# A change to a kernel

A Trainium2 kernel in raw Bass. Each change is traced through the code before it is run; then its result is given, and at the end why.

## The inputs

From the reference program:

~~~python
D_MODEL = 1024
BATCH = 1
SEQ = 256
DEPTH = 2
N_A_LAYERS = DEPTH // 2
N_B_LAYERS = DEPTH - N_A_LAYERS
N_DENSE = (DEPTH + 1) // 2
N_MOE = DEPTH // 2
CONV_K = 31
N_HEADS = 16
HEAD_DIM = D_MODEL // N_HEADS
MOBA_BLOCK = 256
MOBA_TOPK = 3
Q_CHUNK = 32
D_FF = ((8 * D_MODEL // 3 + 255) // 256) * 256
N_EXPERTS = 8
TOP_K_EXPERTS = 2
D_FF_EXPERT = 7 * D_MODEL // 2
ALPHA = (2.0 * DEPTH) ** 0.25
BETA = (8.0 * DEPTH) ** -0.25
LN_EPS = 1e-5
NEG_INF = -1e30
ADA_INIT = 0.5
DEPTH_2 = 1
CHUNK = 64
N_PREV_CHUNKS = 8
BAND = (N_PREV_CHUNKS + 1) * CHUNK
HEAD_DIM_2 = 64
N_HEADS_ATTN = 8
N_HEADS_RWKV = 8
D_ATTN = N_HEADS_ATTN * HEAD_DIM_2
D_RWKV = N_HEADS_RWKV * HEAD_DIM_2
REL_CLIP = 128
DECAY_LORA = 64
AAA_LORA = 64
MV_LORA = 32
GATE_LORA = 160
N_GROUPS = 4
EXPERTS_PER_GROUP = 8
N_EXPERTS_2 = N_GROUPS * EXPERTS_PER_GROUP
TOP_K_IN_GROUP = 2
D_EXPERT = 256
D_PLE = 256
DEEPNORM_ALPHA = (2 * DEPTH_2) ** 0.25
DEEPNORM_BETA = (8 * DEPTH_2) ** -0.25
Q0 = 0
def setup_inputs(seed=0):
    out = dict(first_inputs(seed))
    for name, value in second_inputs(seed + 1).items():
        if name != "x":
            out[name + "_2"] = value
    return out
def setup_inputs(seed=0):
    import zlib
    import numpy as np
    out = dict(_drawn_inputs(seed))
    spreads = {}
    factors = {'ada_b': 3.056,
     'conv_in_b': 4.486,
     'conv_dw_b': 4.397,
     'conv_norm_b': 5.362,
     'conv_out_b': 3.159,
     'kv_ada_b': 4.901,
     'router_b': 2.863,
     'rel_bias_2': 36.92,
     'decay_up_2': 7.658,
     'aaa_base_2': 6.919,
     'k_k_2': 54.183,
     'k_a_2': 8.0,
     'r_k_2': 3.43,
     'gn_g_2': 29.677,
     'gn_b_2': 38.956,
     'router_grp_bias_2': 8.0,
     'router_exp_bias_2': 21.713,
     'w_branch_attn_2': 2.682}
    for name, (base, spread) in spreads.items():
        noise = np.random.default_rng([zlib.crc32(name.encode()), seed]).standard_normal(out[name].shape)
        drawn = base * np.exp(spread * noise) if base else spread * noise
        out[name] = jnp.asarray(drawn.astype(out[name].dtype))
    for name, factor in factors.items():
        out[name] = (out[name] * factor).astype(out[name].dtype)
    return out
~~~

## The kernel

This version passes the check below. Parts that the changes do not touch are left out, as marked.

~~~python
import math
from contextlib import ExitStack
import concourse.bass as bass
from concourse import mybir
F32 = mybir.dt.float32
F32R = mybir.dt.float32r
I32 = mybir.dt.int32
ALU = mybir.AluOpType
ACT = mybir.ActivationFunctionType
AX = mybir.AxisListType.X
P = 128
UNIT = 2048
PE_BLOCKS = 4
SLOTS = 128
RAW, SPLIT = 6, 3
# ... lines 16 to 18 left out
class Tally:
# ... lines 20 to 23 left out
    def sem(self, name):
        if name not in self.sems:
            self.sems[name] = self.ctx.enter_context(self.nc.semaphore(name.replace(" ", "_")))
        return self.sems[name]
    def mark(self, label, sem, value):
        self.marks[label] = (sem, value)
    def at(self, label):
        if label not in self.marks and not self.known:
            return self.sem("stored"), 1
        sem, value = self.marks.get(label) or self.known[label]
        return self.sem(sem), value
class Engine:
    def __init__(self, tally, eng, name):
        self.t, self.eng, self.name = tally, eng, name
        self.stage = "start"
        self.last = None
    def tick(self, label=None):
        name = f"{self.name} {self.stage}"
        self.t.count[name] = self.t.count.get(name, 0) + 1
        self.last = (name, self.t.count[name])
        if label:
            self.t.mark(label, *self.last)
        return self.t.sem(name)
    def own(self):
        return self.t.sem(self.last[0]), self.last[1]
# ... lines 49 to 61 left out
    at, n = {}, 0
    for name, rows in (("conv_dw_w", 31), ("conv_dw_b", 1), ("conv_norm_g", 1), ("conv_norm_b", 1),
                       ("conv_out_b", 1), ("conv_in_b", 2), ("ada_b", 12), ("kv_ada_b", 2),
                       ("ln_g", 4), ("ln_b", 4), ("ln_in_g_2", 1), ("ln_in_b_2", 1), ("ln_g_2", 3),
                       ("ln_b_2", 3), ("c", 1), ("tok_mix_2", 3), ("decay_base_2", 1),
                       ("aaa_base_2", 1), ("k_k_2", 1), ("k_a_2", 1), ("r_k_2", 1), ("gn_g_2", 1),
                       ("gn_b_2", 1)):
        at[name] = n
        n += rows
    return at, n
def block_pair(nc, A, out, known):
    D, S = 1024, A["x"].shape[1]
    KT, TT = D // P, S // P
# ... lines 75 to 78 left out
    TAPS = A["conv_dw_w"].shape[1]
    PAD = TAPS - 1
# ... lines 81 to 87 left out
    def add(key, w, c0, cols=256, kt=KT, split=True, r0=0):
        src = w[r0:r0 + kt * P, c0:c0 + cols].rearrange("(k p) n -> p k n", p=P)
# ... lines 90 to 137 left out
    m1 = Moe("m1", experts=8, together=1, first=len(units), groups=1, f=A["moe_w2"].shape[2])
# ... lines 139 to 142 left out
    for n in range(m1.N):
        e, c = divmod(n, m1.per)
        for h in range(2):
            for what, c0 in ((0, 512 * c), (2, m1.f + 512 * c)):
                src = w13[e, 512 * h:512 * h + 512, c0:c0 + 512].rearrange("(k p) n -> p k n", p=P)
                moe_src[m1.first + m1.unit(n, what + h)] = [src[:, 2 * i:2 * i + 2, :] for i in range(2)]
            src = w2[e, 512 * c + 256 * h:512 * c + 256 * h + 256, :].rearrange("(k p) n -> p k n", p=P)
# ... lines 150 to 175 left out
    for n in range(m2.N):
        for h in range(2):
# ... lines 178 to 181 left out
            src = A["exp_down_2"][0][2 * n + h].rearrange("(k p) n -> p k n", p=P)
# ... lines 183 to 186 left out
    at_unit = {u[0]: n for n, u in enumerate(units)}
# ... lines 188 to 191 left out
    split_before = [0]
    for u in units:
        split_before.append(split_before[-1] + u[1])
    with ExitStack() as ctx:
        T = Tally(nc, ctx, known)
# ... lines 197 to 199 left out
        ring_raw = sb("ring_raw", [P, RAW, UNIT])
        ring_hi = sb("ring_hi", [P, SPLIT, UNIT], F32R)
        ring_lo = sb("ring_lo", [P, SPLIT, UNIT], F32R)
        bank = [ctx.enter_context(nc.psum_tensor(f"bank{i}", [P, 512], F32)) for i in range(8)]
        xT = sb("xT", [P, KT, S])
        arena = nc.sbuf_base
        Hh, Hl = sb("Hh", [P, KT, S], F32R), sb("Hl", [P, KT, S], F32R)
# ... lines 207 to 212 left out
        tA, tB, tD, scr, tC = (sb(n, [P, KT, S]) for n in ("tA", "tB", "tD", "scr", "tC"))
        xg_hi = nc.alloc_sbuf_tensor_at("xg_hi", [P, 8, KT, P], F32R, offset=arena)
        xg_lo = nc.alloc_sbuf_tensor_at("xg_lo", [P, 8, KT, P], F32R, offset=arena + 4 * 8 * KT * P)
# ... lines 216 to 218 left out
        uT = sb("uT", [P, KT, PAD + S])
        psel = nc.alloc_sbuf_tensor_at("psel", [P, TT, 8 * P], F32R, offset=uT_at)
        gb = sb("gb", [P, KT])
        ident = sb("ident", [P, P])
        means = sb("means", [P, P])
        perm = sb("perm", [P, P])
        mh_at = nc.sbuf_base
# ... lines 226 to 231 stand in the diff
        FOLDS = {"ffnin": (0, 0, 4, 3), "kv": (1, 2, 1, 0), "q": (1, 1, 1, 0), "m1": (2, 1, 4, 3)}
        fold = sb("fold", [P, len(FOLDS), 2, KT])
        alibi = sb("alibi", [P, 3 * P])
        pr = sb("pr", [P, 4, 3 * P])
        prT = sb("prT", [P, 3, 3 * P])
        small = sb("small", [P, 4, 6])
        ones = sb("ones", [P, P])
        before = sb("before", [P, P])
# ... lines 240 to 242 left out
        EM, GM = 32, 4
# ... lines 244 to 253 left out
        rw = sb("rw", [P, KT, EM + GM])
# ... lines 255 to 267 left out
        raw_landed = [ctx.enter_context(nc.semaphore(f"raw_landed{i}")) for i in range(RAW)]
# ... lines 269 to 278 left out
        def landed(e, n):
            e.eng.wait_ge(T.sem(f"raw_landed {n % RAW}"), 32 * (n // RAW + 1))
        GROUPS = {"A": [0, 1, 2, 3], "B": [4, 5], "C": [6, 7], "D": [4, 5, 6, 7],
                  "q0": [0, 1, 2], "q1": [3, 4, 5], "state": [7], "y": [6]}
        def take(pe, job, group="A"):
            i = T.rot.get(group, 0)
            T.rot[group] = i + 1
            b = GROUPS[group][i % len(GROUPS[group])]
            if T.occupant.get(b):
                pe.eng.wait_ge(*T.at("ev " + T.occupant[b]))
            T.occupant[b] = job
            T.banks[job] = b
            return bank[b]
        def ps(job):
            return bank[T.known.get("bank", {}).get(job, 0)]
# ... lines 294 to 296 left out
        def folded(name, kt):
            return [fold[:, list(FOLDS).index(name), i, kt:kt + 1] for i in range(2)]
        def affine_of(name, kt):
            if name in FOLDS:
                return folded(name, kt)
            g, b, i = {"b2": ("ln_in_g_2", "ln_in_b_2", 0), "ple": ("ln_g_2", "ln_b_2", 1),
                       "ln4": ("ln_g", "ln_b", 3), "m2": ("ln_g_2", "ln_b_2", 0), "out": ("ln_g_2", "ln_b_2", 2)}[name]
            return [col(g, kt, i), col(b, kt, i)]
        def col(name, kt, i=0):
# ... lines 306 to 311 stand in the diff
        Q2, K2 = tD[:, 0:4, :], tD[:, 4:8, :]
        V2 = tC[:, 0:4, :].rearrange("p (a k) t -> p a (k t)", a=TT)
        MA = GlF[:, :, :]
        prF, prTF, sF, gF = flat(pr), flat(prT), flat(scr), flat(HlF)
        m_su, m_sl16, m_d16 = (alibi[:, P * i:P * i + P] for i in range(3))
        m_o32, m_o64, m_d64 = prF[:, 1024:1152], prTF[:, 1024:1152], uF[:, 2048:2176]
        four = lambda t: t.rearrange("p (i n) -> p i n", i=4)
        bc4 = lambda m: m.unsqueeze(1).to_broadcast([P, 4, P])
        rt_, kt_, bt_, at_ = tA[:, 0:4, :], tA[:, 4:8, :], tC[:, 4:8, :], tB[:, 4:8, :]
        bonus = tB[:, 0:4, :]
# ... lines 322 to 328 left out
        ZV = ZV1, ZV2[:, :]
# ... lines 330 to 351 left out
        nxt = {"act": 0, "dve": 0}
# ... lines 353 to 366 left out
                                     ACT.Copy).then_inc(T.sem("hi_done"), 1)
        def split_lo(dve, upto):
            while nxt["dve"] <= min(upto, len(units) - 1):
                n = nxt["dve"]
                if units[n][4] is None:
                    break
                nxt["dve"] += 1
                key, split, kt, c, _ = units[n]
                if not split:
                    continue
                i = split_before[n]
                landed(dve, n)
                dve.eng.wait_ge(T.sem("hi_done"), i + 1)
                if i >= SPLIT:
                    dve.eng.wait_ge(T.sem("unit_done"), done_at(after_split(i - SPLIT)))
                nc.vector.tensor_tensor(ring_lo[:, i % SPLIT, 0:kt * c], ring_raw[:, n % RAW, 0:kt * c],
                                        ring_hi[:, i % SPLIT, 0:kt * c].bitcast(F32),
                                        ALU.subtract).then_inc(T.sem("lo_done"), 1)
# ... lines 385 to 469 left out
        def rwkv_pe(pe):
# ... lines 471 to 489 left out
            def tok(a):
                cs = slice(a * P, (a + 1) * P)
# ... lines 492 to 494 left out
            def outer(a, name, l, rr):
                cs = slice(a * P, (a + 1) * P)
# ... lines 497 to 565 left out
            def state_u(c):
# ... lines 567 to 574 left out
                src = Pm if c else ZV[0]
# ... lines 576 to 680 left out
        def lora_act(act):
            run = nc.scalar.activation
            for j in range(2):
                act.eng.wait_ge(*T.at(f"mm zw {j}"))
                for i in range(2):
                    run(wide[:, 2 * j + i, :], ps(f"zw {j}")[:, i * S:(i + 1) * S], ACT.Sigmoid,
                                 bias=col("decay_base_2", 2 * j + i)).then_inc(act.tick(f"ev zw {j}"), 1)
# ... lines 688 to 978 left out
        as_mapped = (1, 0, 3, 2, 5, 4, 7, 6)
# ... lines 980 to 1062 left out
                eng.wait_ge(T.sem("hi_done"), SB + i + 1)
                eng.wait_ge(T.sem("lo_done"), SB + i + 1)
# ... lines 1065 to 1187 left out
                    .then_inc(T.sem("hi_done"), 1)
# ... lines 1189 to 1191 left out
                dve.eng.wait_ge(T.sem("hi_done"), at + 1)
                nc.vector.tensor_tensor(ring_lo[:, at % SPLIT, :], ring_raw[:, n % RAW, :],
                                        ring_hi[:, at % SPLIT, :].bitcast(F32), ALU.subtract).then_inc(T.sem("lo_done"), 1)
# ... lines 1195 to 1274 left out
        def moe_dve(dve, m, z, counted=None):
# ... lines 1276 to 1353 left out
            for hf in range(2):
# ... lines 1355 to 1364 left out
                for j in range(0 if hf else 4):
                    dve.eng.wait_ge(*T.at(f"{nm} tok_hi {j}"))
                    hi_, dst, src = tok_parts(m, j)
# ... lines 1368 to 1420 left out
            def hidden(n):
# ... lines 1422 to 1425 left out
                g, src = n // m.per, bank[value_bank(n)]
                w = 512 if m.G == 1 else 256
                for e in range(512 // w):
                    cs = slice(e * w, (e + 1) * w)
# ... lines 1430 to 1537 left out
        def rest_dve(dve, m, z, again=None):
# ... lines 1539 to 1654 left out
        def softmax_rest(dve, name, heads, bias, lo, hi, between=None, ahead=None):
            tt, ts, stt = nc.vector.tensor_tensor, nc.vector.tensor_scalar, nc.vector.scalar_tensor_tensor
            dve.eng.wait_ge(*T.at("alibi"))
            for i in range(heads + 5):
# ... lines 1659 to 1688 left out
                if i >= 5 and (i - 5) % 2 == 1:
                    k = (i - 5) // 2
                    dve.eng.wait_ge(*T.at(f"hi {name} o {k}"))
                    tt(lo[:, k, :], ps(f"{name} o {k}")[:, 0:S], hi[:, k, :].bitcast(F32),
                                ALU.subtract).then_inc(dve.tick(f"ev {name} o {k}"), 1)
# ... lines 1694 to 1696 left out
        def _(eng):
            sp = Engine(T, eng, "sp")
            def small_load(label, dst, src):
                eng.dma_start(dst, src).then_inc(T.sem(label), 16)
                T.count[label] = T.count.get(label, 0) + 16
                T.mark(label, label, T.count[label])
            def load(n):
                _, _, kt, c, src = units[n]
                dst = view(ring_raw, n % RAW, kt, c)
                half = kt // 2
                for h in range(2):
                    eng.dma_start(dst[:, h * half:(h + 1) * half, :], src[:, h * half:(h + 1) * half, :])\
                       .then_inc(raw_landed[n % RAW], 16)
# ... lines 1710 to 1726 left out
            def rel_bias():
                sp.eng.wait_ge(*T.at("a1 done"))
                n_rel = A["rel_bias_2"].shape[1]
                rb = A["rel_bias_2"]
                back = bass.AP(rb.tensor, rb.offset + n_rel - 1, [[n_rel, HEADS2], [-1, n_rel]])
                with nc.allow_non_contiguous_dma(reason="a small table, read backwards"):
                    small_load("rel landed", rel[:, P - 1:P - 1 + n_rel], back)
            def spread():
                sp.eng.wait_ge(*T.at("m1 done"))
                sp.eng.wait_ge(*T.at("rel ready"))
                for h in range(HEADS2):
                    row = rel[h:h + 1, :]
# ... lines 1739 to 1745 stand in the diff
                sp.eng.wait_ge(*T.at("gu2 cleared"))
                small_load("lora landed", gu2[96:P, :], A["gate_up_2"][0, P:P + 32, :])
            for n, (key, split, kt, c, src) in enumerate(units):
                if n == m1.first + m1.units + 2:
                    rest_sp(sp, m1, m1_w(0), m1_w(1), m1_down)
                if n == m2.first + m2.units + 2:
# ... lines 1752 to 1757 stand in the diff
                if key == ("rw", 6):
                    spread()
                if key == ("rw", 7):
                    lora()
                if key == ("gb", 0):
                    sp.eng.wait_ge(*T.at("m1 done"))
                    small_load("m2 router landed", rw[:, :, 0:32], A["router_exp_2"][0].rearrange("(k p) n -> p k n", p=P))
                    small_load("m2 router landed", rw[:, :, 32:36], A["router_grp_2"][0].rearrange("(k p) n -> p k n", p=P))
                    small_load("m2 router landed", rbias[:, 0:32], A["router_exp_bias_2"].to_broadcast([P, 32]))
                    small_load("m2 router landed", rbias[:, 32:36], A["router_grp_bias_2"].to_broadcast([P, 4]))
                if key == ("pp", 0):
                    sp.eng.wait_ge(*T.at("m2 psel read"))
                    small_load("p landed", p_in, A["p_2"][0, 0].rearrange("(a p) d -> p a d", p=P))
                if key == ("w_out", 0):
                    sp.eng.wait_ge(*T.at("mm yu 1"))
# ... lines 1773 to 1775 left out
                if units[m][1]:
                    sp.eng.wait_ge(T.sem("hi_done"), split_before[m] + 1)
                    sp.eng.wait_ge(T.sem("lo_done"), split_before[m] + 1)
                else:
                    sp.eng.wait_ge(T.sem("unit_done"), done_at(m))
                if src is None:
                    for h in range(2):
# ... lines 1783 to 1786 left out
                        eng.dma_start(dst, part).then_inc(raw_landed[n % RAW], 16)
# ... lines 1788 to 1790 left out
            for a in range(TT):
                sp.eng.wait_ge(*T.at(f"out {a}"))
                eng.dma_start(out[0, a * P:(a + 1) * P, :], y[:, a, :]).then_inc(T.sem("stored"), 16)
            eng.wait_ge(T.sem("stored"), 16 * TT)
        @block.gpsimd
        def _(eng):
            pool = Engine(T, eng, "pool")
            eng.memset(ident[:, :], 0.0).then_inc(pool.tick(), 1)
            pool.eng.wait_ge(*pool.own())
            eng.affine_select(out=ident[:, :], in_=ident[:, :], compare_op=ALU.not_equal, fill=1.0,
                                        base=0, pattern=[[-1, P]], channel_multiplier=1).then_inc(pool.tick("ident"), 1)
            pool.eng.wait_ge(*pool.own())
            eng.tensor_tensor(row_of[:, :], ident[:, 0:64:32], ident[:, 64:P:32], ALU.add).then_inc(pool.tick("row of"), 1)
            eng.memset(scr[:, 0, :], 0.0).then_inc(pool.tick("c padded"), 1)
            eng.memset(tA[:, 0:4, :], 0.0).then_inc(pool.tick("rows cleared"), 1)
# ... lines 1806 to 1811 left out
            eng.memset(means[:, :], 1.0 / D).then_inc(pool.tick("means"), 1)
            eng.memset(eps[:, 0:1], LN_EPS).then_inc(pool.tick(), 1)
            eng.memset(eps[:, 1:2], GN_EPS).then_inc(pool.tick("eps"), 1)
            eng.memset(uT[:, :, 0:PAD], 0.0).then_inc(pool.tick("u padded"), 1)
# ... lines 1816 to 1855 left out
                eng.memset(m, 1.0).then_inc(pool.tick(), 1)
                pool.eng.wait_ge(*pool.own())
                eng.affine_select(out=m, in_=m, compare_op=op, fill=0.0, base=0,
                                            pattern=[[sign, P]], channel_multiplier=-sign).then_inc(pool.tick(), 1)
                keep_blocks(m, n)
            eng.memset(m_d16, 1.0).then_inc(pool.tick(), 1)
            keep_blocks(m_d16, 16)
            for m in (m_su, m_sl16, m_d16):
                stack(m)
            T.mark("chunk masks", *pool.last)
            pool.eng.wait_ge(*T.at("m1 psel read"))
# ... lines 1867 to 1873 stand in the diff
            keep_blocks(m_d64, 64)
            T.mark("head mask", *pool.last)
            pool.eng.wait_ge(*T.at("a2 done"))
            pool.eng.wait_ge(*T.at("Gh b2"))
            for m, n in ((m_o32, 32), (m_o64, 64)):
                eng.memset(m, 1.0).then_inc(pool.tick(), 1)
                keep_blocks(m, n)
            pool.eng.wait_ge(*pool.own())
            eng.tensor_tensor(m_o64, m_o64, m_o32, ALU.subtract).then_inc(pool.tick(), 1)
            pool.eng.wait_ge(*pool.own())
            eng.tensor_tensor(m_o32, m_o32, m_d16, ALU.subtract).then_inc(pool.tick(), 1)
# ... lines 1885 to 1888 left out
        def _(eng):
            pe = Engine(T, eng, "pe")
            mm = nc.tensor.matmul
            def ready(n):
                if units[n][1]:
                    pe.eng.wait_ge(T.sem("hi_done"), split_before[n] + 1)
                    pe.eng.wait_ge(T.sem("lo_done"), split_before[n] + 1)
                else:
                    landed(pe, n)
            def unit_end(ins, n, job=None):
                ins.then_inc(T.sem("unit_done"), 1)
                if job:
                    T.mark("mm " + job, "unit_done", done_at(n))
            def columns(key, job, Xh, Xl, fresh=None, group="A"):
# ... lines 1903 to 1908 left out
                for blk in range(c // P):
                    o = banks[blk // 2][:, (blk % 2) * S:(blk % 2 + 1) * S]
                    for k in range(kt):
                        if fresh and blk == 0:
                            pe.eng.wait_ge(*T.at(f"hi {fresh} {k // 2 if fresh == 'convo' else k}"))
                            pe.eng.wait_ge(*T.at(f"lo {fresh} {k if fresh == 'a1 o' else k // 2}"))
                        cs = slice(blk * P, (blk + 1) * P)
# ... lines 1916 to 1921 left out
            def columns_by_block(named, Xh, Xl, fresh):
                ns = [at_unit[key] for key, _ in named]
                banks = [take(pe, job) for _, job in named]
                for k in range(KT):
                    pe.eng.wait_ge(*T.at(f"hi {fresh} {k // 2 if fresh == 'convo' else k}"))
                    pe.eng.wait_ge(*T.at(f"lo {fresh} {k // 2}"))
                    for n, b, (_, job) in zip(ns, banks, named):
# ... lines 1929 to 1931 left out
                        for blk in range(2):
                            o, cs = b[:, blk * S:(blk + 1) * S], slice(blk * P, (blk + 1) * P)
# ... lines 1934 to 1940 left out
            def rows_of(key, job, Xh, Xl):
# ... lines 1942 to 1946 left out
                for t in range(TT):
                    o = b[:, t * c:(t + 1) * c]
                    ts = slice(t * P, (t + 1) * P)
# ... lines 1950 to 1986 left out
            def keep_busy(n, group="A"):
                b = GROUPS[group][T.rot.get(group, 0) % len(GROUPS[group])]
                if T.occupant.get(b):
                    pe.eng.wait_ge(*T.at("ev " + T.occupant[b]))
                for _ in range(n):
                    mm(bank[b][:, 0:P], ident[:, :], means[:, :], start=True, stop=True)
            pe.keep_busy = keep_busy
            def ln_stats(name, z, before=0, behind=0, order=range(KT), between=None, summed=False):
                pe.eng.wait_ge(*T.at("means"))
                if before:
                    keep_busy(before)
                b = take(pe, "ln " + name)
                if summed:
                    pe.eng.wait_ge(*T.at(f"sum {name} 2"))
                    for k in range(2):
                        mm(b[:, 0:S], means[:, :], tC[:, k, :], start=(k == 0), stop=False)
                for i, k in enumerate(order):
                    if summed and k < 6:
                        continue
                    pe.eng.wait_ge(*T.at(f"z {name} {k}"))
                    last = mm(b[:, 0:S], means[:, :], z[:, k, :], start=(i == 0), stop=(i == KT - 1))
                last.then_inc(pe.tick(f"mm mean {name}"), 1)
                if between:
                    between()
                else:
                    keep_busy(6)
                b = take(pe, "lv " + name)
                for k in range(KT):
                    pe.eng.wait_ge(*T.at(f"square {name} {k // 2}"))
                    last = mm(b[:, 0:S], means[:, :], tC[:, k, :], start=(k == 0), stop=(k == KT - 1))
                last.then_inc(pe.tick(f"mm var {name}"), 1)
                if behind:
                    keep_busy(behind)
# ... lines 2020 to 2041 left out
            def conv_a_0(b, blk, k0):
                wh, wl = weights(at_unit["conv a", 0])
                o, cs = b[:, blk * S:(blk + 1) * S], slice(blk * P, (blk + 1) * P)
# ... lines 2045 to 2067 left out
            b2 = take(pe, "turn rest", "B")
            rest = lambda l, v: b2[:, KT * (v - 2):KT * (v - 1)]
            for what, which in conv_order:
# ... lines 2071 to 2083 left out
                for tap in (i, i + 1):
# ... lines 2085 to 2087 left out
                    for r in range(2):
                        rows = slice(64 * r, 64 * r + 64)
# ... lines 2090 to 2099 left out
            for j in range(4):
                if j:
                    columns(("conv_out", j), f"out0 {j}", Gh, Gl)
                else:
                    columns_by_block([(("conv_out", 0), "out0 0")], Gh, Gl, "convo")
                    b3 = take(pe, "turn kv", "B")
# ... lines 2106 to 2114 left out
            def ffn_down(j):
# ... lines 2116 to 2122 left out
                for cb in range(KT):
                    cs = slice(cb * P, (cb + 1) * P)
# ... lines 2125 to 2170 left out
            attention(pe, "a1", HEADS, tD, tB, tC[:, :, :].rearrange("p (a k) t -> p a (k t)", a=TT), between)
            for j in range(4):
                columns(("wo", j), f"wo {j}", Hh, Hl, None if j else "a1 o")
            ln_stats("ln2", tA, summed=True, between=lambda: adaptive(1, 20, None))
            for j in (21, 22, 23):
                adaptive(1, j, None)
            pe.stage = "m1"
            def last_rows():
# ... lines 2179 to 2187 stand in the diff
            for j in range(2):
                rows_of(("v2", j), f"v2 {j}", Hh, Hl)
            lora_pe(pe)
            columns(("q2", 0), "q2 0", Hh, Hl)
            gate_lora_pe(pe)
            columns(("q2", 1), "q2 1", Hh, Hl)
            head_sums_pe(pe, "ss", norms, "k squared")
            for j in range(2):
                columns(("k2", j), f"k2 {j}", Hh, Hl)
            columns(("ga", 0), "ga 0", Hh, Hl)
# ... lines 2198 to 2205 left out
            pe.eng.wait_ge(*T.at("Gh b2"))
            pe.eng.wait_ge(*T.at("Gl b2"))
# ... lines 2208 to 2213 left out
            pe.eng.wait_ge(*T.at("Hl mix"))
# ... lines 2215 to 2221 left out
            pe.eng.wait_ge(*T.at("p landed"))
            transposes("pT", [(2 * k + a, p_in[:, a, k * P:(k + 1) * P]) for k in range(2) for a in range(TT)], "D")
            def projected(i):
# ... lines 2225 to 2228 left out
                for blk in (2 * i, 2 * i + 1):
                    o, cs = b[:, (blk % 2) * S:(blk % 2 + 1) * S], slice(blk * P, (blk + 1) * P)
# ... lines 2231 to 2254 left out
        def _(eng):
# ... lines 2256 to 2261 left out
            def ln(name):
                for h in range(4):
                    act.eng.wait_ge(*T.at(f"centred {name} {h}"))
                    run(tC[:, 2 * h:2 * h + 2, :], tA[:, 2 * h:2 * h + 2, :], ACT.Square)\
                        .then_inc(act.tick(f"square {name} {h}"), 1)
                act.eng.wait_ge(*T.at("eps"))
                run(warm[:, :], eps[:, 0:1], ACT.Sqrt)
                act.eng.wait_ge(*T.at(f"mm var {name}"))
                act.eng.wait_ge(*T.at("eps"))
                run(stat[:, 0, :], ps("lv " + name)[:, 0:S], ACT.Sqrt, bias=eps[:, 0:1]).then_inc(act.tick(f"ev lv {name}"), 1)
                T.mark(f"std {name}", *act.last)
            def affine_hi(name, of, dst, blocks=range(KT)):
                for k in blocks:
                    act.eng.wait_ge(*T.at(f"normed {of} {k // 2}"))
                    g, b = affine_of(name, k)
                    run(dst[:, k, :], tA[:, k, :], ACT.Identity, scale=g, bias=b).then_inc(act.tick(f"hi {name} {k}"), 1)
            def affine_odd(name, of, dst, label):
                for k in range(1, KT, 2):
                    act.eng.wait_ge(*T.at(f"normed {of} {k // 2}"))
                    g, b = affine_of(name, k)
                    run(dst[:, k, :], tA[:, k, :], ACT.Identity, scale=g, bias=b).then_inc(act.tick(f"{label} {k}"), 1)
# ... lines 2283 to 2294 left out
            def small_load(label, dst, src):
                eng.dma_start(dst, src).then_inc(T.sem(label), 16)
                T.count[label] = T.count.get(label, 0) + 16
                T.mark(label, label, T.count[label])
# ... lines 2299 to 2348 left out
            for j in range(4):
                split_hi(act, at_unit[("conv g", j)] + 2)
                act.eng.wait_ge(*T.at(f"mm conv g {j}"))
                for b in range(2):
                    k = 2 * j + b
                    run(tC[:, k, :], ps(f"conv g {j}")[:, b * S:(b + 1) * S], ACT.Sigmoid,
                                 bias=col("conv_in_b", k, 1)).then_inc(act.tick(f"ev conv g {j}"), 1)
# ... lines 2356 to 2359 left out
            for j in range(4):
                act.eng.wait_ge(*T.at(f"normed conv {j}"))
                for k in (2 * j, 2 * j + 1):
                    run(tD[:, k, :], tA[:, k, :], ACT.Silu, bias=col("conv_norm_b", k),
                                 scale=col("conv_norm_g", k)).then_inc(act.tick(), 1)
# ... lines 2365 to 2369 left out
            def gated(l, v, key, job, bias=None):
                for j in range(4):
# ... lines 2372 to 2376 left out
                    for b in range(2):
                        k = 2 * j + b
                        run(tB[:, k, :], ps(f"{job} {j}")[:, b * S:(b + 1) * S], ACT.Identity,
                                     scale=mod(l, v, k), bias=gb[:, k:k + 1] if bias else 0.0).then_inc(act.tick(f"ev {job} {j}"), 1)
# ... lines 2381 to 2411 left out
            for i in range(4):
                act.eng.wait_ge(*T.at(f"ffn down {NP - 1}"))
                act.eng.wait_ge(*T.at("mods 0 5"))
                for b in range(2):
                    k = 2 * i + b
                    run(tB[:, k, :], ps(f"ffn acc {i}")[:, b * S:(b + 1) * S], ACT.Identity,
                                 scale=mod(0, 5, k)).then_inc(act.tick(f"ev ffn acc {i}"), 1)
# ... lines 2419 to 2428 left out
            for j in range(4):
# ... lines 2430 to 2433 left out
                run(tB[:, 2 * j:2 * j + 2, :], ps(f"k {j}")[:, :].rearrange("p (k t) -> p k t", k=2),
                             ACT.Copy).then_inc(act.tick(f"ev k {j}"), 1)
                T.mark(f"a1 kT {j}", *act.last)
            V = tC[:, :, :].rearrange("p (a k) t -> p a (k t)", a=TT)
            for j in range(4):
                split_hi(act, at_unit[("v", j)] + 2)
                act.eng.wait_ge(*T.at(f"mm v {j}"))
                run(V[:, :, 256 * j:256 * j + 256],
                             ps(f"v {j}")[:, :].rearrange("p (a c) -> p a c", a=TT), ACT.Copy).then_inc(act.tick(f"ev v {j}"), 1)
            T.mark("a1 v", *act.last)
            for j in range(4):
                split_hi(act, at_unit[("q", j)] + 2)
                act.eng.wait_ge(*T.at(f"mm q {j}"))
                run(tD[:, 2 * j:2 * j + 2, :], ps(f"q {j}")[:, :].rearrange("p (k t) -> p k t", k=2),
                             ACT.Copy, scale=0.125).then_inc(act.tick(f"ev q {j}"), 1)
# ... lines 2449 to 2457 left out
            moe_hi(act, m1, 1)
            ln("ln2")
            act.stage = "m1"
            affine_odd("m1", "ln2", tD, "f m1")
            row_out(1, 5, 0)
            act.eng.wait_ge(*T.at("scaled residual"))
            def residual_of_m1(blocks):
                for k in blocks:
                    run(xT[:, k, :], tA[:, k, :], ACT.Identity, scale=col("ln_g", k, 2), bias=col("ln_b", k, 2))\
                        .then_inc(act.tick("x m1"), 1)
# ... lines 2468 to 2478 stand in the diff
                w = 2 if j < 7 else 1
                k = (2 * j) % 8
                if j >= 4:
                    act.eng.wait_ge(*T.at(f"mix {j - 4}"))
                run(uT[:, k:k + w, PAD:PAD + S],
                             ps(f"rw {j}")[:, 0:w * S].rearrange("p (k t) -> p k t", k=w), ACT.Copy).then_inc(act.tick(f"ev rw {j}"), 1)
            for j in range(2):
                split_hi(act, at_unit[("v2", j)] + 2)
                act.eng.wait_ge(*T.at(f"mm v2 {j}"))
                run(V2[:, :, 256 * j:256 * j + 256], bank_view(ps(f"v2 {j}")), ACT.Copy).then_inc(act.tick(f"ev v2 {j}"), 1)
# ... lines 2489 to 2492 left out
            for key, dst, sc in (("q2", Q2, 0.125), ("k2", K2, 1.0)):
                for j in range(2):
                    split_hi(act, at_unit[(key, j)] + 2)
                    act.eng.wait_ge(*T.at(f"mm {key} {j}"))
                    run(dst[:, 2 * j:2 * j + 2, :],
                                 ps(f"{key} {j}")[:, :].rearrange("p (k t) -> p k t", k=2), ACT.Copy, scale=sc).then_inc(act.tick(f"ev {key} {j}"), 1)
# ... lines 2499 to 2569 left out
        def _(eng):
            dve = Engine(T, eng, "dve")
            tt, ts, stt = nc.vector.tensor_tensor, nc.vector.tensor_scalar, nc.vector.scalar_tensor_tensor
# ... lines 2573 to 2582 left out
            def low_pair(name, f, dst, hi, j):
                s = slice(2 * j, 2 * j + 2)
                dve.eng.wait_ge(*T.at(f"hi {name} {2 * j + 1}"))
                dve.eng.wait_ge(*dve.own())
                tt(dst[:, s, :], f[:, s, :], hi[:, s, :].bitcast(F32), ALU.subtract).then_inc(dve.tick(f"lo {name} {j}"), 1)
# ... lines 2588 to 2607 left out
            def ln(name, even=None, hole=None, low=None):
                def map_even(k):
                    g, b = affine_of(even[0], k)
                    dve.eng.wait_ge(*T.at(f"normed {name} {k // 2}"))
                    ts(even[1][:, k, :], tA[:, k, :], g, b, ALU.mult, ALU.add).then_inc(dve.tick(f"{even[2]} {k}"), 1)
                b = ps("ln " + name)
                dve.eng.wait_ge(*T.at(f"mm mean {name}"))
                for h in range(4):
                    s = slice(2 * h, 2 * h + 2)
                    tt(tA[:, s, :], tA[:, s, :], b[:, 0:S].unsqueeze(1).to_broadcast([P, 2, S]), ALU.subtract)\
                        .then_inc(dve.tick(f"centred {name} {h}"), 1)
                T.mark("ev ln " + name, *dve.last)
                if hole:
                    hole()
                dve.eng.wait_ge(*T.at(f"std {name}"))
                nc.vector.reciprocal(stat[:, 1, :], stat[:, 0, :]).then_inc(dve.tick(), 1)
                dve.eng.wait_ge(*dve.own())
                for h in range(4):
                    s = slice(2 * h, 2 * h + 2)
                    dve.eng.wait_ge(*T.at(f"square {name} {h}"))
                    tt(tA[:, s, :], tA[:, s, :], stat[:, 1, :].unsqueeze(1).to_broadcast([P, 2, S]),
                                ALU.mult).then_inc(dve.tick(f"normed {name} {h}"), 1)
                    if even and h:
                        map_even(2 * h - 2)
                    if low:
                        if h:
                            low_pair(*low, h - 1)
                        map_pair(low[0], low[1], h)
                if even:
                    map_even(6)
                if low:
                    low_pair(*low, 3)
                dve.eng.wait_ge(*dve.own())
# ... lines 2641 to 2668 left out
            nc.vector.tensor_scalar(c, c, 1.0, None, ALU.add).then_inc(dve.tick("bias"), 1)
# ... lines 2670 to 2727 left out
            for j in range(NP + 1):
                if j < NP:
# ... lines 2730 to 2742 left out
                    tt(Gl[:, g:g + 2, :], tC[:, g:g + 2, :], Gh[:, g:g + 2, :].bitcast(F32),
                                ALU.subtract).then_inc(dve.tick(f"fl {j}"), 1)
# ... lines 2745 to 2775 left out
            for name in ("ln_g", "ln_b"):
                c = cols[:, :, ROW[name] + 2]
                ts(c, c, ALPHA, None, ALU.mult).then_inc(dve.tick("scaled residual"), 1)
            residual("ln2", "wo", "wo")
            ln("ln2", ("m1", tD, "f m1"), lambda: moe_lo(dve, m1, 1))
            dve.stage = "m1"
            def z_of_m1(k, f):
                return stt(tA[:, k, :], f, mod(1, 5, k), xT[:, k, :], ALU.mult, ALU.add)
            def input_of_m1(done, sem):
                for k in range(KT):
                    done(ts(tD[:, k, :], xT[:, k, :], 1.0 / ALPHA, None, ALU.mult))
                dve.eng.wait_ge(sem, KT)
                for k in range(KT):
# ... lines 2789 to 2800 stand in the diff
                dve.eng.wait_ge(*T.at(f"ev rw {j}"))
                w = 2 if j < 7 else 1
                k = (2 * j) % 8
                u = uT[:, k:k + w, :]
                d = (tA if j < 4 else tB)[:, k:k + w, :]
                tt(d, u[:, :, PAD - 1:PAD - 1 + S], u[:, :, PAD:PAD + S], ALU.subtract).then_inc(dve.tick(), 1)
                dve.eng.wait_ge(*dve.own())
                for i in range(w):
# ... lines 2809 to 2811 left out
                    stt(d[:, i, :], d[:, i, :], mu, u[:, i, PAD:PAD + S], ALU.mult, ALU.add).then_inc(dve.tick(f"mix {j}"), 1)
# ... lines 2813 to 2828 left out
            dve.eng.wait_ge(*T.at("bias landed"))
# ... lines 2830 to 2920 left out
        A = {name: nc.dram_tensor(f"in_{name}", arrays[f"in_{name}"].shape,
                                  _mybir.dt.from_np(arrays[f"in_{name}"].dtype), kind="ExternalInput").ap()
             for name in _INS}
# ... lines 2924 to 2929 left out
~~~

## The check

Each version is built for the chip and then run in the instruction-level simulator with its race detector on. The run must end, and the outputs must be finite and agree with the reference within bounds. A version can fail by a data race, a semaphore race, a deadlock, NaN or inf, wrong values, a read of memory that it has not written, or a refusal by the build. The simulator fills memory that was never written with NaN and refuses most reads of bytes that still belong to an earlier tile.

## Change 1, to the kernel above

~~~diff
--- before.py
+++ after.py
@@ -226,6 +226,10 @@
         mh = sb("mh", [P, 8, P], F32R)
         stat = nc.alloc_sbuf_tensor_at("stat", [P, 2, S], F32, offset=mh_at)
         gg = nc.alloc_sbuf_tensor_at("gg", [P, 4, S], F32, offset=mh_at)[:, :, :]
+        ROWS = ("ln3", "ln4")
+        bn = nc.alloc_sbuf_tensor_at("bn", [P, len(ROWS), TT, 2, 6], F32, offset=mh_at)
+        moments = nc.alloc_sbuf_tensor_at("moments", [P, len(ROWS), TT, 2], F32, offset=mh_at + 256)
+        scales = nc.alloc_sbuf_tensor_at("scales", [P, len(ROWS), TT, 3], F32, offset=mh_at + 512)
         eps = sb("eps", [P, 2])
         warm = sb("warm", [P, 1])
         row_of = sb("row_of", [P, 2])
@@ -306,6 +310,18 @@
             r = ROW[name] + i
             return cols[:, kt, r:r + 1]
         flat = lambda t: t[:, :, :].rearrange("p a b -> p (a b)")
+        by_token = lambda t: t[:, :, :].rearrange("p (a k) t -> p a (k t)", a=TT)
+        x3 = by_token(tA)
+        g3, b3 = flat(tB)[:, 0:D], flat(tB)[:, D:2 * D]
+        half_row = lambda c: slice(512 * c, 512 * c + 512)
+        def row_stat(name, a, what):
+            i = ROWS.index(name)
+            if what == "mean":
+                return moments[:, i, a, 0:1]
+            if what == "var":
+                return moments[:, i, a, 1:2]
+            j = ("std", "rstd", "shift").index(what)
+            return scales[:, i, a, j:j + 1]
         uF = flat(uT)
         rel = prT[0:HEADS2, 0, :]
         du, gu1, gu2 = (flat(scr)[:, 512 * i:512 * i + 512] for i in range(3))
@@ -1739,7 +1755,7 @@
                     src = bass.AP(row.tensor, row.offset + P - 1, [list(row.ap[0]), [-1, P], [1, S]])
                     small_load("bias landed", relb[:, h, :], src)
             def lora():
-                sp.eng.wait_ge(*T.at("centred ln3 3"))
+                sp.eng.wait_ge(*T.at("moments ln3 1"))
                 small_load("lora landed", du[0:64, :], A["decay_up_2"][0])
                 small_load("lora landed", du[64:P, :], A["aaa_up_2"][0])
                 small_load("lora landed", gu1, A["gate_up_2"][0, 0:P, :])
@@ -1752,6 +1768,9 @@
                     rest_sp(sp, m2, m2_w("exp_gate_2"), m2_w("exp_up_2"), m2_down)
                 if n == m1.first + 24:
                     rel_bias()
+                    sp.eng.wait_ge(*T.at("z ln2 7"))
+                    small_load("ln3 rows landed", g3, A["ln_g"].rearrange("a b d -> (a b) d")[3:4, :].to_broadcast([P, D]))
+                    small_load("ln3 rows landed", b3, A["ln_b"].rearrange("a b d -> (a b) d")[3:4, :].to_broadcast([P, D]))
                 if key == ("conv_out", 0):
                     small_load("m1 router landed", rw[:, :, 0:8], A["router_w"][0].rearrange("(k p) n -> p k n", p=P))
                     small_load("m1 router landed", rbias[:, 0:8], A["router_b"].to_broadcast([P, 8]))
@@ -1867,7 +1886,13 @@
             eng.memset(uT[:, :, PAD - 1:PAD], 0.0).then_inc(pool.tick("u padded again"), 1)
             pool.eng.wait_ge(*T.at("rel landed"))
             eng.tensor_copy(rel[:, 0:P - 1], rel[:, P - 1:P].to_broadcast([HEADS2, P - 1])).then_inc(pool.tick("rel ready"), 1)
-            pool.eng.wait_ge(*T.at("centred ln3 3"))
+            n = at_unit[("rw", 1)]
+            at = split_before[n]
+            pool.eng.wait_ge(T.sem("hi_done"), at + 1)
+            pool.eng.wait_ge(T.sem("lo_done"), at)
+            eng.tensor_tensor(ring_lo[:, at % SPLIT, :], ring_raw[:, n % RAW, :], ring_hi[:, at % SPLIT, :].bitcast(F32),
+                              ALU.subtract).then_inc(T.sem("lo_done"), 1)
+            pool.eng.wait_ge(*T.at("moments ln3 1"))
             eng.memset(gu2, 0.0).then_inc(pool.tick("gu2 cleared"), 1)
             pool.eng.wait_ge(*T.at("shifted"))
             eng.memset(m_d64, 1.0).then_inc(pool.tick(), 1)
@@ -2179,9 +2204,24 @@
                 turn_row(turned)
             moe_pe(pe, m1, tD, last_rows)
             rest_pe(pe, m1, tD)
-            ln_stats("ln3", tA, 2, 16)
+            zT = {(a, c): take(pe, f"zT {a} {c}", "D") for c in range(2) for a in range(TT)}
+            for k in range(KT):
+                pe.eng.wait_ge(*T.at(f"z ln3 {k}"))
+                for a in range(TT):
+                    last = nc.tensor.transpose(zT[a, k // 4][:, (k % 4) * P:(k % 4 + 1) * P],
+                                               tA[:, k, a * P:(a + 1) * P], ident[:, :])
+                if k % 4 == 3:
+                    last.then_inc(pe.tick(f"mm zT {k // 4}"), 1)
+            keep_busy(70)
             pe.stage = "b2"
-            ln_stats("ln4", tA, 0, 20, as_mapped)
+            for j in range(4):
+                b = take(pe, f"nT {j}", "D")
+                for a in range(TT):
+                    pe.eng.wait_ge(*T.at(f"normal ln4 {a} {j // 2}"))
+                    for i in range(2):
+                        cs = slice((2 * j + i) * P, (2 * j + i + 1) * P)
+                        last = nc.tensor.transpose(b[:, i * S + a * P:i * S + (a + 1) * P], x3[:, a, cs], ident[:, :])
+                last.then_inc(pe.tick(f"mm nT {j}"), 1)
             columns_by_block([(("rw", j), f"rw {j}") for j in range(2)], Hh, Hl, "b2")
             for j in range(2, 8):
                 columns(("rw", j), f"rw {j}", Hh, Hl)
@@ -2468,11 +2508,28 @@
             moe_act(act, m1, lambda: residual_of_m1(range(0, 1)), lambda: residual_of_m1(range(1, KT)))
             rest_act(act, m1)
             split_hi(act, at_unit[("rw", 1)])
-            ln("ln3")
-            affine_odd("ln4", "ln3", tA, "z ln4")
+            run(warm[:, :], eps[:, 0:1], ACT.Sqrt)
             act.stage = "b2"
-            ln("ln4")
-            affine_hi("b2", "ln4", Hh)
+            def row_std(name, a):
+                act.eng.wait_ge(*T.at(f"moments {name} {a}"))
+                run(row_stat(name, a, "std"), row_stat(name, a, "var"), ACT.Sqrt, bias=eps[:, 0:1])\
+                    .then_inc(act.tick(f"std {name} {a}"), 1)
+            def normal(name, a, c):
+                act.eng.wait_ge(*T.at(f"scales {name} {a}"))
+                run(x3[:, a, half_row(c)], x3[:, a, half_row(c)], ACT.Identity, scale=row_stat(name, a, "rstd"),
+                    bias=row_stat(name, a, "shift")).then_inc(act.tick(f"normal {name} {a} {c}"), 1)
+            for a in range(TT):
+                row_std("ln3", a)
+            row_std("ln4", 0)
+            normal("ln4", 0, 0)
+            normal("ln4", 0, 1)
+            row_std("ln4", 1)
+            normal("ln4", 1, 1)
+            for k in range(KT):
+                act.eng.wait_ge(*T.at(f"mm nT {k // 2}"))
+                g, b = affine_of("b2", k)
+                run(Hh[:, k, :], ps(f"nT {k // 2}")[:, (k % 2) * S:(k % 2 + 1) * S], ACT.Identity, scale=g, bias=b)\
+                    .then_inc(act.tick(f"hi b2 {k}"), 1)
             for j in range(8):
                 split_hi(act, at_unit[("rw", j)] + 2)
                 act.eng.wait_ge(*T.at(f"mm rw {j}"))
@@ -2789,12 +2846,68 @@
                     done(ts(tD[:, k, :], tD[:, k, :], mod(1, 4, k), mod(1, 3, k), ALU.mult, ALU.add))
             moe_dve(dve, m1, z_of_m1, lambda: biased("turn 1 5", [(1, 5)]))
             rest_dve(dve, m1, z_of_m1, input_of_m1)
-            ln("ln3", ("ln4", tA, "z ln4"), lambda: split_lo(dve, at_unit[("rw", 1)]))
             dve.stage = "b2"
-            ln("ln4", low=("b2", xT, Hl, Hh))
+            def row_sums(name, a, c, src):
+                nc.vector.bn_stats(bn[:, ROWS.index(name), a, c, :], src).then_inc(dve.tick(), 1)
+            def row_moments(name, a):
+                i = ROWS.index(name)
+                dve.eng.wait_ge(*dve.own())
+                nc.vector.bn_aggr(moments[:, i, a, :], bn[:, i, a, :, :]).then_inc(dve.tick(f"moments {name} {a}"), 1)
+            def row_scale(name, a):
+                dve.eng.wait_ge(*T.at(f"std {name} {a}"))
+                nc.vector.reciprocal(row_stat(name, a, "rstd"), row_stat(name, a, "std")).then_inc(dve.tick(f"rstd {name} {a}"), 1)
+            def row_shift(name, a):
+                dve.eng.wait_ge(*dve.own())
+                stt(row_stat(name, a, "shift"), row_stat(name, a, "mean"), -1.0, row_stat(name, a, "rstd"),
+                    ALU.mult, ALU.mult).then_inc(dve.tick(f"scales {name} {a}"), 1)
+            def gained(a):
+                dve.eng.wait_ge(*T.at("ln3 rows landed"))
+                for c in range(2):
+                    stt(x3[:, a, half_row(c)], ps(f"zT {a} {c}")[:, :], row_stat("ln3", a, "mean"), g3[:, half_row(c)],
+                        ALU.subtract, ALU.mult).then_inc(dve.tick(f"ev zT {a} {c}"), 1)
+            def biased_rows(a):
+                dve.eng.wait_ge(*dve.own())
+                for c in range(2):
+                    stt(x3[:, a, half_row(c)], x3[:, a, half_row(c)], row_stat("ln3", a, "rstd"), b3[:, half_row(c)],
+                        ALU.mult, ALU.add).then_inc(dve.tick(), 1)
+            for c in range(2):
+                dve.eng.wait_ge(*T.at(f"mm zT {c}"))
+                for a in range(TT):
+                    row_sums("ln3", a, c, ps(f"zT {a} {c}")[:, :])
+            for a in range(TT):
+                row_moments("ln3", a)
+            dve.eng.wait_ge(*dve.own())
+            gained(0)
+            row_scale("ln3", 0)
+            biased_rows(0)
+            gained(1)
+            row_scale("ln3", 1)
+            for c in range(2):
+                row_sums("ln4", 0, c, x3[:, 0, half_row(c)])
+            row_moments("ln4", 0)
+            biased_rows(1)
+            row_scale("ln4", 0)
+            row_shift("ln4", 0)
+            dve.eng.wait_ge(*dve.own())
+            for c in range(2):
+                row_sums("ln4", 1, c, x3[:, 1, half_row(c)])
+            row_moments("ln4", 1)
+            row_scale("ln4", 1)
+            row_shift("ln4", 1)
+            dve.eng.wait_ge(*dve.own())
+            ts(x3[:, 1, half_row(0)], x3[:, 1, half_row(0)], row_stat("ln4", 1, "mean"), row_stat("ln4", 1, "rstd"),
+               ALU.subtract, ALU.mult).then_inc(dve.tick("normal ln4 1 0"), 1)
+            for j in range(4):
+                dve.eng.wait_ge(*T.at(f"mm nT {j}"))
+                for k in (2 * j, 2 * j + 1):
+                    g, b = affine_of("b2", k)
+                    ts(xT[:, k, :], ps(f"nT {j}")[:, (k % 2) * S:(k % 2 + 1) * S], g, b, ALU.mult, ALU.add)\
+                        .then_inc(dve.tick(), 1)
+                low_pair("b2", xT, Hl, Hh, j)
+                T.mark(f"ev nT {j}", *dve.last)
             T.mark("Hl b2", *dve.last)
-            dve.eng.wait_ge(*T.at("mm mean ln4"))
-            dve.eng.wait_ge(*T.at("mm var ln4"))
+            nxt["dve"] = at_unit[("rw", 2)]
+            dve.eng.wait_ge(T.sem("lo_done"), split_before[at_unit[("rw", 1)]] + 1)
             dve.eng.wait_ge(*T.at("u padded again"))
             for j in range(8):
                 split_lo(dve, at_unit[("rw", j)] + 2)
~~~

### Trace

1. The hunks in order.
 - Allocations: `bn`, `moments`, `scales` at `mh_at`, +256, +512, over `mh`, `stat` and `gg`.
 - Views: `x3` over tA; `g3`, `b3` over both halves of tB; `row_stat`.
 - `lora()` on SP now waits for "moments ln3 1" instead of "centred ln3 3".
 - SP at `n == m1.first + 24`: waits "z ln2 7", then two DMAs into tB on "ln3 rows landed".
 - Pool: a new low split of ("rw", 1) into `ring_lo`, incrementing `lo_done`; `gu2` waits "moments ln3 1".
 - PE: transposes `zT` (four banks of group D, banks 4 to 7), 70 filler matmuls, transposes `nT` (four takes of D), in place of two `ln_stats`.
 - ACT: row std, row normalisation, then `Hh` from the `nT` banks.
 - DVE: `bn_stats`/`bn_aggr`, the row affine on x3, `xT` and Hl from the `nT` banks, and `nxt["dve"]` set to ("rw", 2).

2. Sizes of the statistics. `bn` is 2*2*2*6*4 = 192 bytes, below 256. `moments` is 2*2*2*4 = 32 bytes, from 256 to 288. `scales` is 2*2*3*4 = 48 bytes, from 512 to 560. `mh` is 8*128*4 = 4096 bytes, so all fit without touching each other. No new space is taken.

3. `lo_done` with two incrementers. Let at = split_before[rw 1]. Pool runs `pool.eng.wait_ge(T.sem("lo_done"), at)` and then makes the value at+1. DVE later waits for `split_before[at_unit[("rw", 1)]] + 1` before its next split, so counts at+1 (Pool) and at+2 (DVE) come in a fixed order. Slot reuse: Pool has no `unit_done` wait of its own, but it waits `hi_done` at+1. Whether ACT's `split_hi` waits for the slot's former unit is in lines left out. That the low part of ("rw", 0) is already made depends on `moe_dve`, also left out. Nothing printed shows a fault here.

4. What does the DMA into tB meet? tB is [P, 8, 256] fp32, 8192 bytes, and g3 plus b3 fill all of it. `arena = nc.sbuf_base` is taken just before `Hh`, and `xg_hi` sits at `offset=arena`, `xg_lo` at `arena + 4 * 8 * KT * P` = arena + 32768. Each is 32768 bytes, so the pair covers arena to arena + 65536. `Hh`, `Hl` take 16384; lines 207 to 212 are left out; then come tA, tB, tD, scr, tC at 8192 each. If those lines hold only a Gh and Gl pair of 16384, tA is at 32768, tB at 40960 to 49152, and tB is `xg_lo[:, 2:4]`, that is experts 2 and 3.

5. Is that overlap supported elsewhere? `input_of_m1` rebuilds tD from xT for `rest_dve`, although "f m1" had already filled tD; this fits tD having been overwritten during m1, and tD lies just after tB. The old waits on "centred ln3 3" before filling `scr` fit too. m1 has 8 experts of 7 chunks (3584/512), and the units named per chunk number about 6, so `m1.first + 24` lies in expert 0. The DMA would come while later experts still need their gathered rows. "z ln2 7" orders only the attention residual's reads of tB. This is a strong suspicion of an unordered overwrite, but the sizes in lines 207 to 212 and the uses of `xg_lo` are not printed, so it is likely rather than proved.

6. `zT` banks. `take(pe, ..., "D")` is called four times, giving four different banks. For c = 0, 1 and a = 0, 1, k runs 0 to 7 and `(k % 4) * P` fills columns 0 to 511. Transposes k = 0..3 end with "mm zT 0", k = 4..7 with "mm zT 1". DVE waits "mm zT c" before `bn_stats`. Only DVE reads these banks. x3 overwrites tA in `gained(0)`, after "mm zT 1" has completed, hence after every PE read of tA. This closes.

7. Row arithmetic. `gained` forms (z - mean)*g; `biased_rows` multiplies by rstd and adds b; that is the ln3 affine. `biased_rows(0)` follows an own-wait that covers both `gained(0)` and `row_scale`. `row_sums("ln4", 0, ...)` follows `biased_rows(0)` with several instructions and no printed wait after its last increment: between them are `gained(1)`, with its wait on the landed rows, and `row_scale("ln3", 1)`, which waits "std ln3 1". The `biased_rows(0)` results are separated from their reader by three intervening DVE ops. The Trainium skill's VectorE page measures one intervening op as removing the stale read; a strict detector might ask for more, which the page does not settle.

8. ACT `normal("ln4", 0, 0)` waits "scales ln4 0"; that count comes after DVE's work on row 0, so x3 row 0 is ready. Row 1 is divided: ACT takes half 1, DVE half 0. PE waits "normal ln4 a c" for c = j // 2, with a = 0, 1: labels (0,0), (0,1), (1,0), (1,1) all exist. This closes.

9. The `nT` banks. Job `nT j` holds blocks 2j and 2j+1 in one bank of [P, 512] fp32: columns `i * S + a * P`. PE increments "mm nT j" once the bank is full. ACT then runs, for k = 2j and 2j+1, `act.eng.wait_ge(*T.at(f"mm nT {k // 2}"))` and reads `ps(f"nT {k // 2}")`. DVE runs `dve.eng.wait_ge(*T.at(f"mm nT {j}"))` and reads `ps(f"nT {j}")` for the same k.

10. Does anything order the two readers? For j = 0, both engines are released by the same "mm nT 0". ACT reads columns 0:256 for k = 0 and DVE the same columns for k = 0, all 128 partitions. DVE's wait on ACT's "hi b2 1" sits inside `low_pair`, after both of DVE's PSUM reads. ACT never waits for DVE here. For j = 1, 2 and 3 the pattern repeats: ACT needs only "mm nT j", DVE needs that plus its own earlier work. So a ScalarE read and a VectorE read of one bank and all four quadrants are unordered.

11. Is read against read harmless? The Trainium skill's PSUM page says no: two engines on one bank and quadrant collide, ScalarE read with VectorE read included, on 20 of 20 runs, with wrong data. The printed attention code follows the safer form: `dve.eng.wait_ge(*T.at(f"hi {name} o {k}"))` precedes DVE's read of `ps(f"{name} o {k}")`. The new `xT` reads have no such wait.

12. Bank release. `T.mark(f"ev nT {j}", *dve.last)` comes after `low_pair`, which waited for "hi b2 2j+1", so the next taker is ordered after both engines. That closes reuse but not the overlap in step 10.

13. Weighing. The DMA into tB during m1 would be met first, and unordered with the experts' reads if the overlap of step 4 holds. The collision on the `nT` banks rests wholly on printed lines and arises on the natural schedule, since one increment frees both readers. Both are unordered accesses to one memory. The forecast is a data race, with a PSUM bank conflict as the proved instance; wrong values would be the next possibility if the detector ignored both.

Verdict before the run: it fails with a data race (chance of passing: 21 in 100).

### Result

The version read memory that it had not written, or went out of bounds.

~~~text
RuntimeError: Attempt to read data for sbuf tensor xg_lo_54 (id: 24) accessed memory that's potentially conflicting with
  - tB (line 198, 
~~~

## Trying a fix

Steps 4 and 5: xg_lo_54 is the overlapped tensor, tB (line 198; the message is cut there) its overwriter through g3 and b3. The rows must land after m1's reads, hence the ("rw", 6) point. Steps 10 and 7 supply two further missing waits, also mended.

~~~diff
--- before.py
+++ after.py
@@ -1769,11 +1769,11 @@
                 if n == m1.first + 24:
                     rel_bias()
-                    sp.eng.wait_ge(*T.at("z ln2 7"))
-                    small_load("ln3 rows landed", g3, A["ln_g"].rearrange("a b d -> (a b) d")[3:4, :].to_broadcast([P, D]))
-                    small_load("ln3 rows landed", b3, A["ln_b"].rearrange("a b d -> (a b) d")[3:4, :].to_broadcast([P, D]))
                 if key == ("conv_out", 0):
                     small_load("m1 router landed", rw[:, :, 0:8], A["router_w"][0].rearrange("(k p) n -> p k n", p=P))
                     small_load("m1 router landed", rbias[:, 0:8], A["router_b"].to_broadcast([P, 8]))
                 if key == ("rw", 6):
+                    sp.eng.wait_ge(*T.at("moments ln3 1"))
+                    small_load("ln3 rows landed", g3, A["ln_g"].rearrange("a b d -> (a b) d")[3:4, :].to_broadcast([P, D]))
+                    small_load("ln3 rows landed", b3, A["ln_b"].rearrange("a b d -> (a b) d")[3:4, :].to_broadcast([P, D]))
                     spread()
                 if key == ("rw", 7):
@@ -2883,4 +2883,5 @@
             gained(1)
             row_scale("ln3", 1)
+            dve.eng.wait_ge(*dve.own())
             for c in range(2):
                 row_sums("ln4", 0, c, x3[:, 0, half_row(c)])
@@ -2900,4 +2901,5 @@
             for j in range(4):
                 dve.eng.wait_ge(*T.at(f"mm nT {j}"))
+                dve.eng.wait_ge(*T.at(f"hi b2 {2 * j + 1}"))
                 for k in (2 * j, 2 * j + 1):
                     g, b = affine_of("b2", k)
~~~

"moments ln3 1" follows every "z ln3" and the transposes, so m1 should no longer read tB's bytes. DVE issues it before waiting for the rows, and SP reaches ("rw", 6) without needing ("rw", 0) split, so no cycle appears. ACT's "hi b2" needs nothing later from DVE. The count stays 32. Left-out rest code and Pool's low split, whose slot and order are partly unprinted, remain the risk. Chance of passing: 71 in 100.

The patched version passed the check.

The run confirms that the later load, with the two added waits, passes; the patched version was not run on a chip. No run tested those waits alone. It cures the fault and gives up loading the rows during m1 and overlapping the `nT` reads. "two further missing waits" goes further than step 7, which found three intervening ops and no printed wait, and left open whether that is enough. That SP reaches ("rw", 6) freely, and that m1's last read of `xg_lo` comes before "moments ln3 1", rest on left-out lines. Behind `lora()`'s own wait may be another place; it was not tried.

## Why change 1 failed

The deciding rule comes from the check: it refuses most reads of bytes that still hold another tile's data, here the read of `xg_lo`, even where the write has fully landed. Before the change, no printed line loaded tB during m1.

A chip would likely be harmed: by its name and type `xg_lo` holds the gathered tokens' low parts for the matmuls, and the DMA replaces them. Not run.

The trace in hindsight. Steps 4 and 5 reached the cause and step 13 placed it first in time, but step 13 gave the outcome the wrong class: "The forecast is a data race". The load does lack a wait, yet the read is refused even where the race detector has nothing to report, and the check's text names such a read as its own refusal. The forecast then leaned on the bank finding because it rested on printed lines, although it came later in the program.

The second fault of steps 10 and 11, ScalarE and VectorE reading one `nT` bank, did not show in the first run. The Trainium skill's PSUM page says such reads collide on a chip. The patched version lacks it: DVE waits for the pair's second "hi b2" before it reads the bank. No run shows whether the check would have refused it.

To carry over. When a change writes early into a buffer that an alias also covers, find the alias's last use of the data it then holds in the shared bytes and require the write to be ordered after it. Where the read is ordered after that write, class a read of the replaced bytes as another tile's data, not as a mere race.
